# A change to a kernel

A Trainium2 kernel in Tile. Each change is traced through the code before it is run; then its result is given, and at the end why.

## The reference

~~~python
import math
import jax, jax.numpy as jnp
from jax import lax
import numpy as np
D_MODEL = 1024
BATCH = 1
SEQ = 2048
DEPTH = 1
N_MEM = 256
D_MIX = D_MODEL
RET_WIDTH = D_MIX // 2
RET_HEADS = 4
RET_HEAD_DIM = RET_WIDTH // RET_HEADS
POOL_WIDTH = D_MIX - RET_WIDTH
POOL_WINDOWS = (2, 4, 8, 16)
POOL_GROUP = POOL_WIDTH // len(POOL_WINDOWS)
IN_COLS = 4 * RET_WIDTH + POOL_WIDTH
CHUNK = 128
ROPE_BASE = 10000.0
XA_HEADS = 4
XA_HEAD_DIM = D_MODEL // XA_HEADS
D_FF = ((8 * D_MODEL // 3 + 255) // 256) * 256
CONV_WIDTH = 3
EPS = 1e-6
kernel_name = "hybrid_retention_pool_trunk"
def rmsnorm(x, g):
    x32 = x.astype(jnp.float32)
    y = x32 * lax.rsqrt(jnp.mean(x32 * x32, axis=-1, keepdims=True) + EPS)
    return (y * g.astype(jnp.float32)).astype(x.dtype)
def rope(t, positions):
    dh = t.shape[-1]
    inv_freq = jnp.exp(-math.log(ROPE_BASE) * jnp.arange(0, dh, 2, dtype=jnp.float32) / dh)
    ang = positions.astype(jnp.float32)[..., None] * inv_freq
    cos = jnp.cos(ang)[:, :, None, :].astype(t.dtype)
    sin = jnp.sin(ang)[:, :, None, :].astype(t.dtype)
    t1, t2 = jnp.split(t, 2, axis=-1)
    return jnp.concatenate([t1 * cos - t2 * sin, t2 * cos + t1 * sin], axis=-1)
def retention(q, k, v, positions):
    B, S, _ = q.shape
    H, Dh = RET_HEADS, RET_HEAD_DIM
    dt = q.dtype
    N = S // CHUNK
    q = rope(q.reshape(B, S, H, Dh), positions)
    k = rope(k.reshape(B, S, H, Dh), positions) * (Dh ** -0.5)
    v = v.reshape(B, S, H, Dh)
    def to_chunks(t):
        return t.reshape(B, N, CHUNK, H, Dh).transpose(0, 3, 1, 2, 4)
    qc, kc, vc = to_chunks(q), to_chunks(k), to_chunks(v)
    lg = jnp.log1p(-jnp.exp2(-5.0 - jnp.arange(H, dtype=jnp.float32)))
    idx = jnp.arange(CHUNK, dtype=jnp.float32)
    diff = idx[:, None] - idx[None, :]
    dmat = jnp.where(diff >= 0, jnp.exp(lg[:, None, None] * jnp.maximum(diff, 0.0)), 0.0).astype(dt)
    zeta = jnp.exp(lg[:, None] * (CHUNK - 1 - idx)).astype(dt)
    xi = jnp.exp(lg[:, None] * (idx + 1.0)).astype(dt)
    chunk_decay = jnp.exp(lg * CHUNK).astype(dt)
    scores = jnp.einsum('bhnid,bhnjd->bhnij', qc, kc) * dmat[:, None]
    intra = jnp.einsum('bhnij,bhnjv->bhniv', scores, vc)
    kv = jnp.einsum('bhnjd,bhnjv->nbhdv', kc * zeta[:, None, :, None], vc)
    def step(state, kv_n):
        return state * chunk_decay[None, :, None, None] + kv_n, state
    _, states_before = lax.scan(step, jnp.zeros((B, H, Dh, Dh), dt), kv)
    cross = jnp.einsum('bhnid,nbhdv->bhniv', qc, states_before) * xi[:, None, :, None]
    return (intra + cross).transpose(0, 2, 3, 1, 4).reshape(B, S, H, Dh)
def head_rmsnorm(y, g):
    B, S, H, Dh = y.shape
    y32 = y.astype(jnp.float32)
    y32 = y32 * lax.rsqrt(jnp.mean(y32 * y32, axis=-1, keepdims=True) + EPS)
    return (y32.reshape(B, S, H * Dh) * g.astype(jnp.float32)).astype(y.dtype)
def pool_mixer(u, w, scale):
    B, S, _ = u.shape
    u32 = u.astype(jnp.float32)
    cs = jnp.cumsum(u32, axis=1)
    t1 = jnp.arange(1, S + 1, dtype=jnp.int32)
    groups = []
    for gi, wlen in enumerate(POOL_WINDOWS):
        c = cs[:, :, gi * POOL_GROUP:(gi + 1) * POOL_GROUP]
        lower = jnp.concatenate([jnp.zeros((B, wlen, POOL_GROUP), jnp.float32), c[:, :S - wlen]], axis=1)
        count = jnp.minimum(t1, wlen).astype(jnp.float32)[None, :, None]
        mean = (c - lower) / count
        groups.append(mean - u32[:, :, gi * POOL_GROUP:(gi + 1) * POOL_GROUP])
    pooled = jnp.stack(groups, axis=2).astype(u.dtype)
    out = jnp.einsum('bsgc,gcd->bsgd', pooled, w).reshape(B, S, POOL_WIDTH)
    return out * scale
def cross_attn(h, mem_n, wq, wkv, wo):
    B, S, _ = h.shape
    q = (h @ wq).reshape(B, S, XA_HEADS, XA_HEAD_DIM)
    k, v = jnp.split(mem_n @ wkv, 2, axis=-1)
    k = k.reshape(B, N_MEM, XA_HEADS, XA_HEAD_DIM)
    v = v.reshape(B, N_MEM, XA_HEADS, XA_HEAD_DIM)
    s = jnp.einsum('bshd,bmhd->bhsm', q, k).astype(jnp.float32) * (XA_HEAD_DIM ** -0.5)
    p = jax.nn.softmax(s, axis=-1).astype(v.dtype)
    o = jnp.einsum('bhsm,bmhd->bshd', p, v).reshape(B, S, D_MODEL)
    return o @ wo
def conv_glu_ffn(h, w_up, conv_w, conv_b, w_down):
    a = h @ w_up
    S = a.shape[1]
    a1 = jnp.pad(a, ((0, 0), (1, 0), (0, 0)))[:, :S]
    a2 = jnp.pad(a, ((0, 0), (2, 0), (0, 0)))[:, :S]
    c = conv_w[0] * a2 + conv_w[1] * a1 + conv_w[2] * a + conv_b
    gate, val = jnp.split(c, 2, axis=-1)
    return (jax.nn.silu(gate) * val) @ w_down
def setup_inputs(seed: int = 0) -> dict:
    key = jax.random.key(seed)
    ks = jax.random.split(key, 24)
    def nrm(k, shape, scale):
        return jax.random.normal(k, shape, jnp.float32) * scale
    L = DEPTH
    x = nrm(ks[0], (BATCH, SEQ, D_MODEL), 1.0)
    mem = nrm(ks[1], (BATCH, N_MEM, D_MODEL), 1.0)
    offs = jax.random.randint(ks[2], (BATCH, 1), 0, 1024, dtype=jnp.int32)
    positions = (offs + jnp.arange(SEQ, dtype=jnp.int32)[None, :]).astype(jnp.int32)
    return {
        "x": x,
        "mem": mem,
        "positions": positions,
        "mix_norm_g": 1.0 + nrm(ks[3], (L, D_MODEL), 0.02),
        "w_in": nrm(ks[4], (L, D_MODEL, IN_COLS), D_MODEL ** -0.5),
        "ret_gn_g": 1.0 + nrm(ks[5], (L, RET_WIDTH), 0.02),
        "pool_w": nrm(ks[6], (L, len(POOL_WINDOWS), POOL_GROUP, POOL_GROUP), POOL_GROUP ** -0.5),
        "pool_scale": 0.5 + nrm(ks[7], (L, POOL_WIDTH), 0.1),
        "w_out": nrm(ks[8], (L, D_MIX, D_MODEL), (2.0 * D_MIX) ** -0.5),
        "xa_norm_g": 1.0 + nrm(ks[9], (L, D_MODEL), 0.02),
        "mem_norm_g": 1.0 + nrm(ks[10], (D_MODEL,), 0.02),
        "xa_wq": nrm(ks[11], (L, D_MODEL, D_MODEL), D_MODEL ** -0.5),
        "xa_wkv": nrm(ks[12], (L, D_MODEL, 2 * D_MODEL), D_MODEL ** -0.5),
        "xa_wo": nrm(ks[13], (L, D_MODEL, D_MODEL), (2.0 * D_MODEL) ** -0.5),
        "ffn_norm_g": 1.0 + nrm(ks[14], (L, D_MODEL), 0.02),
        "ffn_w_up": nrm(ks[15], (L, D_MODEL, 2 * D_FF), D_MODEL ** -0.5),
        "ffn_conv_w": nrm(ks[16], (L, CONV_WIDTH, 2 * D_FF), CONV_WIDTH ** -0.5),
        "ffn_conv_b": nrm(ks[17], (L, 2 * D_FF), 0.01),
        "ffn_w_down": nrm(ks[18], (L, D_FF, D_MODEL), (2.0 * D_FF) ** -0.5),
        "final_norm_g": 1.0 + nrm(ks[19], (D_MODEL,), 0.02),
    }
def reference(x, mem, positions, mix_norm_g, w_in, ret_gn_g, pool_w, pool_scale, w_out,
              xa_norm_g, mem_norm_g, xa_wq, xa_wkv, xa_wo, ffn_norm_g, ffn_w_up,
              ffn_conv_w, ffn_conv_b, ffn_w_down, final_norm_g):
    mem_n = rmsnorm(mem, mem_norm_g)
    R = RET_WIDTH
    for l in range(DEPTH):
        h = rmsnorm(x, mix_norm_g[l])
        proj = h @ w_in[l]
        q, k, v, g, u = jnp.split(proj, [R, 2 * R, 3 * R, 4 * R], axis=-1)
        y_ret = jax.nn.silu(g) * head_rmsnorm(retention(q, k, v, positions), ret_gn_g[l])
        y_pool = pool_mixer(u, pool_w[l], pool_scale[l])
        x = x + jnp.concatenate([y_ret, y_pool], axis=-1) @ w_out[l]
        x = x + cross_attn(rmsnorm(x, xa_norm_g[l]), mem_n, xa_wq[l], xa_wkv[l], xa_wo[l])
        x = x + conv_glu_ffn(rmsnorm(x, ffn_norm_g[l]), ffn_w_up[l], ffn_conv_w[l],
                             ffn_conv_b[l], ffn_w_down[l])
    return rmsnorm(x, final_norm_g)
_drawn_inputs = setup_inputs
def setup_inputs(seed=0):
    import zlib
    import numpy as np
    out = dict(_drawn_inputs(seed))
    spreads = {}
    factors = {'mix_norm_g': 4.544,
     'ret_gn_g': 8.0,
     'xa_norm_g': 8.0,
     'mem_norm_g': 8.0,
     'ffn_norm_g': 15.086,
     'ffn_conv_b': 30.091,
     'final_norm_g': 8.057}
    for name, (base, spread) in spreads.items():
        noise = np.random.default_rng([zlib.crc32(name.encode()), seed]).standard_normal(out[name].shape)
        drawn = base * np.exp(spread * noise) if base else spread * noise
        out[name] = __import__('jax').numpy.asarray(drawn.astype(out[name].dtype))
    for name, factor in factors.items():
        out[name] = (out[name] * factor).astype(out[name].dtype)
    return out
~~~

## The kernel

This version passes the check below. Parts that the changes do not touch are left out, as marked.

~~~python
import bisect
import collections
import math
import random
from contextlib import ExitStack
import concourse.bass as bass
import concourse.tile as tile
from concourse import mybir
from concourse._compat import with_exitstack
F32 = mybir.dt.float32
F32R = mybir.dt.float32r
F16 = mybir.dt.float16
# ... lines 13 to 17 left out
P = 128
D = 1024
KT = D // P
SEQ = 2048
NMEM = 256
T = 1024
SUB = 512
NB = SEQ // T
# ... lines 26 to 34 left out
TOP, TOP4 = 15, 13
# ... lines 36 to 49 left out
class Arena:
    def __init__(self, width):
        self.width, self.at, self.freed, self.clock, self.low = width, [], {}, 1, 1 << 30
        self.tiles = []
    def add(self, t, slots):
        self.tiles.append(t)
        for i in range(slots):
            self.freed[len(self.at)] = 0
            self.at.append((len(self.tiles) - 1, i))
# ... lines 59 to 63 left out
    def take(self, n=1, far=False):
        far = len(self.tiles) - 1 if far or n >= 8 else 0
        best = None
        for i in self.freed:
            w, c = self.at[i]
            if n == 1 or (n == 2 and i + 1 in self.freed and self.at[i + 1][0] == w) or (c % n == 0 and self.whole(i, n)):
                split = w > 0 and (n < 8 and self.whole(i, 8)) + (n < 4 and self.whole(i, 4))
                key = (w != far, split, max(self.freed[i + j] for j in range(n)), i)
                if best is None or key < best:
                    best = key
        assert best is not None, f"no room for {n} of {len(self.freed)}"
        i = best[-1]
        for j in range(n):
            del self.freed[i + j]
        self.low = min(self.low, len(self.freed))
        return Region(self, i, n)
class Region:
    def __init__(self, arena, first, n):
        self.arena, self.first, self.n = arena, first, n
        t, c = arena.at[first]
# ... lines 84 to 86 left out
        self.h = self.r.bitcast(F16) if t.dtype == F32 else None
    def pair(self, j=0, w=SUB):
        at = 2 * SUB * j
        return self.h[:, at : at + w], self.h[:, at + w : at + 2 * w]
    def free(self):
        for j in range(self.n):
            assert self.first + j not in self.arena.freed
            self.arena.freed[self.first + j] = self.arena.clock
            self.arena.clock += 1
# ... lines 96 to 109 stand in the diff
        n *= c
    return n
class Operand:
    def __init__(self, a, rings):
        b = a.bass_ap
        t = b.tensor
        self.name, self.dtype = t.name, str(b.dtype).split(".")[-1]
        self.ap = [(int(s), int(c)) for s, c in b.ap]
        self.off, self.n = int(b.offset), _count(self.ap)
        self.dram_row = rings["dram"].get(t.name)
        self.dram = self.dram_row is not None or type(t).__name__ != "Tile"
# ... lines 121 to 125 left out
    def keys(self):
# ... lines 127 to 129 left out
        if self.dram:
# ... lines 131 to 140 left out
        at = [self.off % self.row]
# ... lines 142 to 180 left out
        self.before, self.behind = {}, {}
# ... lines 182 to 208 left out
    lines, at = collections.defaultdict(Times), {}
# ... lines 210 to 221 left out
        at[v] = t
    return at
def ordered(tc, rings):
    nodes, last, readers = [], {}, collections.defaultdict(list)
    users, turns = collections.defaultdict(list), collections.defaultdict(list)
    for ins in tc.nc.cur_bb.bb.instructions:
# ... lines 228 to 231 left out
        for a in v.reads + v.outs:
            if a.ring is not None and a.name not in users:
                tag, bufs = a.ring
                turns[tag].append(a.name)
# ... lines 236 to 241 left out
            users[a.name].append(v)
# ... lines 243 to 247 left out
        for k in rk:
            readers[k].append(v)
# ... lines 250 to 255 left out
        nodes.append(v)
# ... lines 257 to 274 left out
    def moved(seed, rank, at):
        rnd = random.Random(seed)
        line = sorted((at[v], v.step) for v in nodes if v.engine == "PE")
        gaps = [(b, b - a - w) for (a, w), (b, _) in zip(line, line[1:]) if b - a - w > 50]
        mid = rnd.choices([g for g, _ in gaps], [w for _, w in gaps])[0] + rnd.uniform(-0.8, 0.2) * SPAN
# ... lines 280 to 284 left out
    rank, at = again(forwards(latest))
    for seed in MOVES:
        rank, at = moved(seed, rank, at)
    before = {}
# ... lines 289 to 296 left out
        before[v.engine] = v
@with_exitstack
def trunk(ctx, tc, xT, memT, pos, w_qkgu, w_v, wkv, wqT, wo, wout_r, wout_p, poolT, w_up, w_dn, vecs, consts, outT):
    nc = tc.nc
    pe, act, dve, pool, sp = nc.tensor, nc.scalar, nc.vector, nc.gpsimd, nc.sync
# ... lines 302 to 309 left out
    S = Arena(SUB)
# ... lines 311 to 314 left out
    sp.dma_start(vc, vecs)
# ... lines 316 to 320 left out
    mixg, xag, memg, ffng, fing = (vec(KT) for _ in range(5))
    pscale, gng = vec(4), vec(4)
    cw_at = o
    cw = [vec(2 * NF) for _ in range(3)]
# ... lines 325 to 331 left out
    dmat = [cst(P) for _ in range(HEADS)]
# ... lines 333 to 336 left out
    turns = {"dram": {}}
    def dram(name, shape):
        t = drp.tile(shape, F32, tag=name, name=name)
        turns["dram"][t.name] = math.prod(shape[shape.index(P) + 1 :])
        return t
# ... lines 342 to 349 left out
        dve.memset(more[:, 0:1], 0.0)
        S.add(more, 2 * n)
    X1d = dram("X1d", [NB, KT, P, T])
    X2d = dram("X2d", [NB, KT, P, T])
    Yd = dram("Yd", [KT, P, T])
    Gd = dram("Gd", [NB, NF, P, T])
    Md = dram("Md", [2, KT, P, SUB])
    VWd = dram("VWd", [KT, P, KT, P])
    rope_d = dram("rope_d", [NB, 3, P, SUB])
# ... lines 359 to 364 stand in the diff
    WDd = dram("WDd", [3, KT // 2, 7, P, SUB])
    state = tile_of("state", [P, HEADS, P])
    halo = tile_of("halo", [P, EARLY + LATE, 2, 2])
    phalo = tile_of("phalo", [P, 4, 16])
    ones = tile_of("ones", [P, P])
    ones16 = tile_of("ones16", [P, P], BF16)
    sq = tile_of("sq", [P, 320])
    sq_at = [0]
    scl_t = tile_of("scl_t", [P, 400])
# ... lines 374 to 381 left out
    def counts(n=1):
        sq_at[0] += n
        assert sq_at[0] <= 320
        return sq[:, sq_at[0] - n : sq_at[0]]
    rings = {"mm": [0, 1, 2, 3], "aux": [4, 5, 6], "side": [7]}
    def bank(kind):
        i = rings[kind].pop(0)
        rings[kind].append(i)
        return ring(psp.tile([P, SUB], F32, tag=f"bank{i}", name=nm(kind)), f"bank{i}", 1)
    SUM_ENG, SQ_ENG = dve, dve
    def mmps():
        return bank("mm")
# ... lines 394 to 405 left out
    def stt(out, a, s, b, op0=ALU.mult, op1=ALU.add):
        dve.scalar_tensor_tensor(out=out, in0=a, scalar=s, in1=b, op0=op0, op1=op1)
    def bcast(v, n):
        return v.rearrange("p (a o) -> p a o", o=1).to_broadcast([P, v.shape[1], n])
    def squared(src, col):
        junk = S.take()
        act.activation(junk.f[:, : src.shape[-1]], src, AF.Square, accum_out=col)
        junk.free()
    def power(cols, top):
        s, inv = column(), column()
        e, b = small(1), ring(smp.tile([P, 1], BF16, tag="sb", name=nm("sb"), bufs=4), "sb", 4)
        if cols.shape[1] > 1:
            with nc.allow_low_precision("a bound within one part in 256"):
                dve.reduce_sum(out=b, in_=cols, axis=AX.X)
        else:
            dve.tensor_copy(b, cols)
        ps = bank("side")[:, :1]
        pe.matmul(ps, ones16, b, start=True, stop=True)
        ts(dve, e.bitcast(I32), ps.bitcast(I32), 24, ALU.logical_shift_right)
        ts(dve, s.bitcast(I32), e.bitcast(I32), -float(1 << 23), ALU.mult, float((189 + top) << 23), ALU.add)
        ts(dve, inv.bitcast(I32), e.bitcast(I32), float(1 << 23), ALU.mult, float((65 - top) << 23), ALU.add)
        return s, inv
    def high(src, hi, scale=None):
        if scale is None:
            act.activation(hi, src, AF.Copy)
        else:
            act.activation(hi, src, AF.Identity, scale=scale)
    def low(src, hi, lo, scale=None):
        if scale is None:
            tt(dve, lo, src, hi, ALU.subtract)
        else:
            stt(lo, src, scale, hi, ALU.mult, ALU.subtract)
    def cut(src, pr, scale=None):
        high(src, pr[0], scale)
        low(src, *pr, scale)
    def passes(ps, lhs, rhs, start, stop, more=False):
        (lh, ll), (rh, rl) = lhs, rhs
        pe.matmul(ps, lh, rh, start=start, stop=False, skip_group_check=more)
        pe.matmul(ps, lh, rl, start=False, stop=False, skip_group_check=more)
        pe.matmul(ps, ll, rh, start=False, stop=stop, skip_group_check=more)
    def load(src, far=False):
        r = S.take(far=far)
        sp.dma_start(r.f[:, : src.shape[-1]], src)
        return r
    def rsqrt(y, v):
        t = small(v.shape[1])
        ts(dve, y.bitcast(I32), v.bitcast(I32), -0.5, ALU.mult, 1597463007.0, ALU.add)
        for _ in range(3):
            tt(dve, t, y, y, ALU.mult)
            stt(t, t, -0.5, v, ALU.mult, ALU.mult)
            stt(y, t, 1.5, y, ALU.add, ALU.mult)
    def stats(sums, kind="side"):
        cols = [ap[:, t * P : (t + 1) * P] for ap in sums for t in range(ap.shape[1] // P)]
        n = len(cols)
        ps = bank(kind)
        for t, ap in enumerate(cols):
# ... lines 462 to 473 left out
        ps = bank(kind)[:, :n]
# ... lines 475 to 477 left out
    def tokens_norm(acc, out, scale=1.0):
        y = stats([r.f for r in acc])
        for r in acc:
# ... lines 481 to 486 left out
        for s in range(NS):
            ps = spread(ds[s])
            r = S.take()
            act.activation(r.f, ps, AF.Copy, scale=scale)
            out.append(r)
            yield
    def squares(n, src, acc, eng):
        if n == 0:
            act.activation(acc, src, AF.Square)
        else:
            q = S.take()
            act.activation(q.f, src, AF.Square)
            tt(eng, acc, acc, q.f, ALU.add)
            q.free()
    behind, sides = [iter(())], []
    def finish():
        for _ in behind[0]:
            pass
    def beside(gen, rate=1.0, after=0):
        sides.append([gen, rate, -after * rate])
    def drain(gen=None):
        for s in list(sides):
            if gen is None or s[0] is gen:
                for _ in s[0]:
                    pass
                sides.remove(s)
# ... lines 513 to 521 left out
    scales = {}
    waiting, loaded, ready = [], [], []
    def begin():
        key, srcs, top = waiting.pop(0)
        raw = [load(src) for src in srcs]
# ... lines 527 to 532 left out
    def fetch():
        if not loaded:
            begin()
        key, raw, c, top = loaded.pop(0)
        if c is not None:
            scales[key] = power(c, top)
        up, inv = scales[key]
# ... lines 540 to 544 left out
    def want(key, srcs, top=TOP):
        waiting.append((key, srcs, top))
# ... lines 547 to 552 left out
    def unit(key, rhs, evac, extra=None, ahead=1, order=range(4)):
        while not ready:
            fetch()
        k0, hs, inv = ready.pop(0)
# ... lines 557 to 561 left out
        if extra is not None:
            both = column()
            tt(dve, both, inv, extra, ALU.mult)
            inv = both
        ps = [mmps() for _ in range(NS)]
# ... lines 567 to 582 left out
    def folded_weights():
# ... lines 584 to 595 left out
        raws, first = [], []
        for h in range(2):
            raws.append(S.take(2))
            sp.dma_start(raws[h].f.rearrange("p (k m) -> p k m", m=NMEM), memT.rearrange("(k p) m -> p k m", p=P)[:, 4 * h : 4 * h + 4])
            if h == 0:
                first = [load(flat(wkv[0])[:, i * SUB : (i + 1) * SUB]) for i in range(2)]
        sp.dma_start(cs_t, consts)
        for h in range(2):
# ... lines 604 to 609 left out
            if h == 0:
# ... lines 611 to 616 left out
                first = hs
# ... lines 618 to 637 left out
        def project(n, hs=None):
            hs = hs or pairs_of(flat(wkv[n]))
            ps = mmps()[:, :NMEM]
            for k in range(KT):
                w = [hs[k // 4].r[:, i * SUB + (k % 4) * P : i * SUB + (k % 4 + 1) * P] for i in range(2)]
                passes(ps, w, (mh[:, k], ml[:, k]), k == 0, k == KT - 1)
# ... lines 644 to 646 left out
        def row_pairs(src):
            u = FD.take(2)
            for i in range(2):
                r = load(src[:, i * SUB : (i + 1) * SUB])
# ... lines 651 to 653 left out
        def keep(dst, t, n):
            sp.dma_start(dst, t.f.rearrange("p (n c) -> p n c", n=n))
# ... lines 656 to 660 left out
        begun = [project(0, first)]
        norm = memory_norm()
        next(norm)
        begun.append(project(1))
        next(norm)
        begun.append(project(2))
# ... lines 667 to 685 left out
        for h in range(HEADS):
            dp = [row_pairs(wqT[(2 * h + dt) * P : (2 * h + dt + 1) * P, :]) for dt in range(2)]
            for k2 in range(KT // 2):
                ps = bank("side")
                for j in range(2):
                    for dt in range(2):
                        k = 2 * k2 + j
                        w = [dp[dt].r[:, i * T + k * P : i * T + (k + 1) * P] for i in range(2)]
                        passes(ps[:, j * NMEM : (j + 1) * NMEM], w, (kp4[:, 2 * h + dt, 0], kp4[:, 2 * h + dt, 1]), dt == 0, dt == 1)
                t = S.take()
                for j in range(2):
                    k = 2 * k2 + j
                    act.activation(t.f[:, j * NMEM : (j + 1) * NMEM], ps[:, j * NMEM : (j + 1) * NMEM], AF.Identity, scale=xag[:, k : k + 1])
                squared(t.f, mq[:, 4 * h + k2 : 4 * h + k2 + 1])
                keep(Md[h // 2, 2 * k2 : 2 * k2 + 2, :, (h % 2) * NMEM : (h % 2 + 1) * NMEM].rearrange("k p m -> p k m"), t, 2)
# ... lines 701 to 704 left out
            if h == HEADS - 1:
                kk.free()
                scales["M"] = power(mq, TOP4)
            yield
        for h in range(HEADS):
            dp = [row_pairs(wo[(2 * h + dt) * P : (2 * h + dt + 1) * P, :]) for dt in range(2)]
            for mt in range(2):
                for nh in range(2):
                    ps = bank("side")
                    for dt in range(2):
                        lh = [vp4[:, 2 * h + dt, i, mt * P : (mt + 1) * P] for i in range(2)]
                        w = [dp[dt].r[:, i * T + nh * SUB : i * T + (nh + 1) * SUB] for i in range(2)]
                        passes(ps, lh, w, dt == 0, dt == 1)
                    t, at = S.take(), 4 * h + 2 * mt + nh
                    if nh:
                        act.activation(t.f, ps, AF.Identity, scale=rn[:, mt : mt + 1])
                    else:
                        ts(dve, t.f, ps, rn[:, mt : mt + 1], ALU.mult)
                    squared(t.f, vwq[:, at : at + 1])
                    keep(tiles4(VWd, nh, 2 * h + mt), t, 4)
# ... lines 725 to 728 left out
            if h == HEADS - 1:
                vv.free()
                got = power(vwq, TOP4)
                ts(dve, got[1], got[1], 2.0**-PROB, ALU.mult)
                for j in range(KT // 2):
                    scales["vw", j] = got
# ... lines 735 to 737 left out
        sp.dma_start(r3, poolT.rearrange("g p c -> p g c"))
# ... lines 739 to 742 left out
        for g in range(4):
            u = row_pairs(wout_p[g])
            for nh in range(2):
                ps = bank("side")
                lh = [pw.r[:, i * SUB + g * P : i * SUB + (g + 1) * P] for i in range(2)]
                passes(ps, lh, [u.r[:, i * T + nh * SUB : i * T + (nh + 1) * SUB] for i in range(2)], True, True)
                t = S.take()
                act.activation(t.f, ps, AF.Copy)
                keep(tiles4(WPd, nh, g), t, 4)
# ... lines 752 to 755 left out
    gains = {}
    def gain(name, g, top):
        c = counts()
        junk = S.take()
        act.activation(junk.f[:, :KT], g, AF.Square, accum_out=c)
        junk.free()
        s, inv = power(c, top - 5)
        out = column(KT)
        ts(dve, out, g, s, ALU.mult)
# ... lines 765 to 776 stand in the diff
                    keep[k, s] = x
                yield
        yield from tokens_norm(acc, rb)
        fours = [{} for _ in range(4)]
        for i in range(2 * KT):
            j, h, s = (i % 8 // 2, i // 8, i % 2) if keep else (i // 4, i // 2 % 2, i % 2)
# ... lines 783 to 792 stand in the diff
        for r in rb:
            r.free()
        if keep is not None:
            rest.append(fours)
    def sums_of(four, j, xc):
        return seven(four, keeper(xc, j, far=True), (1, 2, 4, 6))
    def x_sums(rest, xc):
        for fours in rest:
            for j in range(4):
                yield from sums_of(fours[j], j, xc)
        rest.clear()
    def rope_tables(b):
# ... lines 805 to 807 left out
        for s in range(NS):
            at = b * T + s * SUB
            sp.dma_start(pi[64 * s : 64 * s + 64], pos[0:1, at : at + SUB].to_broadcast([64, SUB]))
        A, B1, B2, S_, N_ = (S.take() for _ in range(5))
# ... lines 812 to 827 left out
        stt(sm, b1, r20[0] * 2.0**-20, b3)
        stt(sm, b2, r8[0] * 2.0**-8, sm)
# ... lines 830 to 835 left out
        stt(sm, n, -tau[0], sm)
        for i in (1, 2):
            yield
            stt(a, b1, r20[i] * 2.0**-20, a)
            stt(a, b2, r8[i] * 2.0**-8, a)
            stt(a, n, -tau[i], a)
# ... lines 842 to 845 left out
        for i in range(3):
            stt(sm, n, -tau[i], sm)
# ... lines 848 to 852 left out
        act.activation(b1, sm, AF.Sin, scale=-1.0)
        stt(n, sm, -1.0, sm, ALU.mult, ALU.max)
        act.activation(sm, n, AF.Sin, bias=half_pi, scale=-1.0)
        N_.free()
        for i, r in enumerate((S_, B1, B2)):
            sp.dma_start(rope_d[b, i], r.f)
            r.free()
        yield
    def rope_block(b):
        out = []
        for s in range(NS):
            rows = slice(64 * s, 64 * s + 64)
            c, n = S.take(), S.take()
            for hf in range(2):
                to = slice(64 * hf, 64 * hf + 64)
                sp.dma_start(c.f[to], rope_d[b, 0][rows])
                sp.dma_start(n.f[to], rope_d[b, 1 + hf][rows])
# ... lines 870 to 903 stand in the diff
            gs[g][s] = e or S.take()
            act.activation(gs[g][s].f, src, AF.Silu, scale=iv)
        return take
    def heads_of(b, qk, cs):
        def take(g, s, src, e, iv):
            finish()
            if not cs:
                cs.extend(rope_block(b))
            c, sn = cs[s]
            t, d = S.take(), e or S.take()
            for lo in (0, 64):
                to, at = slice(lo, lo + 64), slice(64 - lo, 128 - lo)
                act.activation(t.f[to], src[at], AF.Identity, scale=iv[at])
            tt(dve, t.f, t.f, sn.f, ALU.mult)
            stt(d.f, src, iv, c.f, ALU.mult, ALU.mult)
            tt(dve, d.f, d.f, t.f, ALU.add)
            t.free()
            qk[g][s] = d
        return take
    def retention(b, h, qkg, v, mix, col):
        q, k, gs = qkg
        st = state[:, h]
        def part(ap, c):
            return ap[:, c * P : (c + 1) * P]
        def four(ap):
            return ap.rearrange("p (c i) -> p c i", c=4)
        class Half:
            def __init__(self, s):
                self.s = s
# ... lines 933 to 939 stand in the diff
                    pe.matmul(part(sc, c), self.ch(k, c), self.ch(q, c), start=True, stop=True)
                for c in range(4):
                    pe.transpose(part(kt, c), self.ch(k, c), ident)
                self.pr, self.kn = S.take(), S.take()
                dm = dmat[h].rearrange("p (o i) -> p o i", o=1).to_broadcast([P, 4, P])
                tt(dve, four(self.pr.f), four(sc), dm, ALU.mult)
                act.activation(self.kn.f, kt, AF.Identity, scale=zeta[:, h : h + 1])
            def states(self):
                self.kv = aux()
                for c in range(4):
                    pe.matmul(part(self.kv, c), part(self.kn.f, c), self.vch(c), start=True, stop=True)
                self.cur = [None if b == 0 and self.s == 0 else st]
                for c in range(3):
                    nxt = part(self.kn.f, c)
                    if self.cur[c] is None:
                        dve.tensor_copy(nxt, part(self.kv, c))
                    else:
                        stt(nxt, self.cur[c], decay[h], part(self.kv, c))
                    self.cur.append(nxt)
            def values(self):
                y = aux()
                for c in range(4):
                    pe.matmul(part(y, c), part(self.pr.f, c), self.vch(c), start=True, stop=self.cur[c] is None)
                    if self.cur[c] is not None:
                        pe.matmul(part(y, c), self.ch(q, c), self.cur[c], start=False, stop=True)
                stt(st, self.cur[3], decay[h], part(self.kv, 3))
                for c in range(4):
                    act.activation(part(self.pr.f, c), part(y, c), AF.Square, accum_out=ss[:, 4 * self.s + c : 4 * self.s + c + 1])
                act.activation(self.kn.f, y, AF.Copy)
            def mixed(self):
                mt = aux()
                for c in range(4):
                    act.activation(part(self.kn.f, c), part(self.kn.f, c), AF.Identity, scale=ss[:, 4 * self.s + c : 4 * self.s + c + 1])
                for c in range(4):
                    pe.transpose(part(mt, c), part(self.kn.f, c), ident)
                t = mix[h, self.s] = self.pr
                stt(t.f, mt, gng[:, h : h + 1], gs[self.s].f, ALU.mult, ALU.mult)
                squared(t.f, col[:, 2 * h + self.s : 2 * h + self.s + 1])
# ... lines 978 to 985 left out
        a.values()
# ... lines 987 to 990 left out
        c.values()
# ... lines 992 to 1000 left out
    def pools_of(b, groups, mix, col):
        held = {}
        def take(i, s, src, e, iv):
            u = S.take(2)
            act.activation(u.f[:, 16 : 16 + SUB], src, AF.Identity, scale=iv)
            if e is not None:
                e.free()
            held[i, s] = u
            if (i, 0) in held and (i, 1) in held:
                for s in range(NS):
                    pooled(groups[i], s, held[i, s])
            elif s == 0:
                pooled(groups[i], s, u)
                held.pop((i, s))
                held[i, 0] = None
        def pooled(g, s, u):
# ... lines 1017 to 1019 left out
            bufs = [S.take(2) for _ in range(2 if g else 1)]
# ... lines 1021 to 1036 left out
            else:
                stt(out.f, d, 1.0 / w, cur, ALU.mult, ALU.subtract)
            squared(out.f, col[:, 8 + 2 * g + s : 8 + 2 * g + s + 1])
# ... lines 1040 to 1042 left out
    def mix_tokens(mix, col, scale, xc, far):
        scale.append(power(col, TOP4))
        yield
        for j in range(4):
            yield from seven({(h, s): mix[j + 4 * h, s] for h in range(2) for s in range(NS)}, keeper(xc, j, scale[0][0], far))
    def attention_tokens(b, xc):
        rb = []
        yield from tokens_norm(acc1[b], rb, float(1 << NORMED))
        for j in range(4):
            four = {}
            for h in range(2):
                for s in range(NS):
                    d = four[h, s] = load(X1d[b, j + 4 * h][:, s * SUB : (s + 1) * SUB])
                    tt(dve, d.f, d.f, rb[s].f, ALU.mult)
                    yield
            yield from seven(four, keeper(xc, j))
        for r in rb:
            r.free()
    def score_weights(M):
        for i in range(7):
            for j in range(4):
                M[i, j] = load(MCd[j, i])
            yield
    def attention(X, M, prob):
        scl, nscl = column(), column()
        ts(dve, scl, scales["M"][1], 2.0 ** -(NORMED + 4), ALU.mult)
        ts(dve, nscl, scales["M"][1], -(2.0 ** -(NORMED + 4)), ALU.mult)
        todo = collections.deque()
        def softmax(e, src):
            mx, sm = small(2), small(2)
            dve.reduce_max(out=mx, in_=src.rearrange("p (h m) -> p h m", h=2), axis=AX.X)
# ... lines 1074 to 1094 left out
        for t in range(4):
            bank_of, e = {}, [None] * 4
            for i in range(7):
# ... lines 1098 to 1101 left out
                for j in range(4):
                    x2 = [a[:, t * P : (t + 1) * P] for a in X[i, j].pair()]
# ... lines 1104 to 1143 left out
        for _ in range(7):
# ... lines 1145 to 1150 left out
    def keeper(xc, j, scale=None, far=False):
# ... lines 1152 to 1155 left out
    def seven(four, keep, which=range(7)):
# ... lines 1157 to 1184 left out
    pending, later, sums, clock, due_at = [], [], [], [0], []
# ... lines 1186 to 1192 left out
    class Member:
        def __init__(self, key, loads, halves, blocks, source=None, sink=None):
# ... lines 1195 to 1215 left out
        def make(self, i):
            w = self.n * P
            if i == 0:
                self.weigh()
            if self.source is not None:
                self.made[i] = S.take()
                sp.dma_start(self.made[i].f[:, :w], self.source[i][:, :w])
                return
            a11, a12, a21, a22 = (self.raw[k].f[:, :w] for k in ((0, 0), (0, 1), (1, 0), (1, 1)))
            if i == 1:
                tt(SUM_ENG, a21, a21, a22, ALU.add)
            elif i == 2:
                tt(SUM_ENG, a11, a21, a11, ALU.subtract)
            elif i == 4:
                tt(SUM_ENG, a21, a22, a11, ALU.subtract)
            elif i == 5:
                tt(SUM_ENG, a12, a12, a11, ALU.subtract)
            self.made[i] = S.take()
            cut((a11, a21, a11, a12, a21, a12, a22)[i], self.made[i].pair(w=w), self.up)
            if self.sink is not None:
                sp.dma_start(self.sink[i][:, :w], self.made[i].f[:, :w])
            for k in {4: [(1, 0)], 5: [(0, 1), (0, 0)], 6: [(1, 1)]}.get(i, ()):
                self.raw[k].free()
# ... lines 1239 to 1334 left out
        def __init__(self, at, b, tiles, take, then=None, **kept):
# ... lines 1336 to 1356 left out
        def __init__(self, key, b, j, loads, src, dst, acc, extra=None, **kept):
# ... lines 1358 to 1369 left out
            def take(q, ps):
                y = self.y[q].f
                stt(y, ps, self.inv, y)
# ... lines 1373 to 1383 left out
    class Down(Member):
# ... lines 1385 to 1394 left out
            def take(q, ps):
                y = Y[b, self.j, q].f
                if self.at == 0 and i in (0, 1, 2, 6):
                    act.activation(y, ps, AF.Identity, scale=self.inv2)
                else:
                    stt(y, ps, self.inv2, y)
# ... lines 1401 to 1455 left out
        def norm(self):
            rb, done = [], list(sums)
            sums.clear()
            def steps():
                yield from tokens_norm(done, rb)
                for n in range(KT):
                    for s in range(NS):
                        t = load(Yd[n][:, s * SUB : (s + 1) * SUB])
                        yield
                        tt(dve, t.f, t.f, rb[s].f, ALU.mult)
                        sp.dma_start(self.outputs(n, s), t.f)
# ... lines 1467 to 1469 left out
            beside(steps(), 1.0)
        def norm_half(self, s):
            ps = spread(diagonals(stats([sums[s].f], "mm"), spare.pop()), "mm")
# ... lines 1473 to 1475 left out
        def last_outputs(self, s, ps, r):
            for n in range(KT):
# ... lines 1478 to 1482 left out
                (act if n % 2 else sp).dma_start(self.outputs(n, s), v)
# ... lines 1484 to 1493 left out
    def down_tokens(b, at, k0, halves, xc):
        c = gsq[b][:, k0 : k0 + 2 * halves]
        gscale[b, at] = power(c, TOP4)
        yield
        for j in range(halves):
            four = {}
            for g in range(2):
                for s in range(NS):
                    four[g, s] = load(Gd[b, k0 + j + g * halves][:, s * SUB : (s + 1) * SUB])
            yield
            yield from seven(four, keeper(xc, j, gscale[b, at][0]))
    class Round:
        def __init__(self, members, free, prep=None, n=None):
            self.members, self.free, self.prep, self.n = members, free, prep, n
    def run(rounds, xcs_of, first=FIRST, ahead=AHEAD):
        items = [(r, m, i) for r, rd in enumerate(rounds) for m in rd.members for i in range(7)]
        members = [m for rd in rounds for m in rd.members]
        made, fetched = 0, 0
        for at, (r, m, i) in enumerate(items):
            rd = rounds[r]
            if m is rd.members[0] and i == 0:
                if rd.prep is not None:
                    drain(rd.prep)
                if r + 1 < len(rounds) and rounds[r + 1].prep is not None:
                    beside(rounds[r + 1].prep, rounds[r + 1].n)
            while made < len(items) and made <= max(at + (AHEAD_DOWN if isinstance(m, Down) else ahead), first):
                _, m2, i2 = items[made]
                while fetched < len(members) and (not m2.raw or (fetched <= members.index(m2) + 1 and i2 >= 3)):
                    members[fetched].fetch()
                    fetched += 1
                m2.make(i2)
                made += 1
# ... lines 1526 to 1532 left out
        drain()
    def kept(f):
        return WUd[f if f < EARLY else f - NF + EARLY + LATE]
    gsq = [counts(NF) for _ in range(NB)]
    gscale, took, Y, spare = {}, {}, {}, []
    X, XA, XC = ([{} for _ in range(NB)] for _ in range(3))
    mix, mcol, XM = ([{} for _ in range(NB)] for _ in range(3))
    mscale = [[] for _ in range(NB)]
    acc1, acc2 = ([[None] * NS for _ in range(NB)] for _ in range(2))
    prob = [{} for _ in range(NB)]
    def project_inputs(b, v, hook):
        kept = lambda at: {"source" if b else "sink": WId[at]}
# ... lines 1545 to 1555 left out
        for p in range(2):
            gs = [[None] * NS for _ in range(2)]
            members.append(In(2 + p, b, (8 + 2 * p, 9 + 2 * p), gates_of(gs), **kept(2 + p)))
            members += [head(2 * p + g, [[None] * NS for _ in range(2)], gs[g]) for g in range(2)]
        run([Round(members, [b])], [X], 4, 4)
    def output_member(b, j, **kept):
        loads = [[flat(wout_r[2 * j + g]), flat(WPd[2 * j + g])] for g in range(2)]
        return Out("out", b, j, loads, lambda n, s: x_tile(b, n, s), X1d, acc1[b], lambda: mscale[b][0][1], **kept)
    def value_member(b, j, **kept):
        loads = [halves_of(VWd[2 * j + g], 4) for g in range(2)]
        return Out("vw", b, j, loads, lambda n, s: X1d[b, n][:, s * SUB : (s + 1) * SUB], X2d, acc2[b], **kept)
    def score_member(j):
        return Member("M", [[Md[g, j], Md[g, j + 4]] for g in range(2)], 4, [], sink=MCd[j])
    def weights_of(members):
        for m in members:
            m.ahead = lambda: None
            m.fetch()
            for _ in range(3):
                yield
            for i in range(7):
                m.make(i)
                m.made[i].free()
# ... lines 1578 to 1580 left out
    class Strip:
        def __init__(self, region, j):
            self.region, self.j = region, j
        def pair(self):
            return self.region.pair(self.j)
        def free(self):
            if self.j == 3:
                self.region.free()
    def attend(b):
        xc = {(i, j): Strip(prob[b][i], j) for i in range(7) for j in range(4)}
        run([Round([value_member(b, j, source=VCd[j]) for j in range(KT // 2)], [b])], [{b: xc}], 4, 4)
    todo = folded_weights()
# ... lines 1593 to 1631 stand in the diff
    project_inputs(1, v, lambda h: None)
    M = {}
# ... lines 1634 to 1640 stand in the diff
    beside(score_weights(M), 0.25)
    project_outputs(0)
    beside(attention_tokens(0, XA[0]), 1.8)
    project_outputs(1)
    for b in range(NB):
        if b:
            beside(weights_of([Up(f, [0], sink=kept(f)) for f in range(EARLY)]), 1.4)
        else:
            beside(weights_of([value_member(0, j, sink=VCd[j]) for j in range(KT // 2)]), 1.4)
        last = attention(XA[b], M, prob[b])
        for r in XA[b].values():
            r.free()
        beside(last, 2.0)
        if b:
            for r in M.values():
                r.free()
            beside(mlp_tokens(0, XC[0]), 1.8)
        else:
            beside(attention_tokens(1, XA[1]), 1.8)
        drain(last)
        attend(b)
    rings.update(mm=[0, 1, 2, 3, 4, 5, 6], side=[7])
    def rounds():
        both = list(range(NB))
        out, xcs = [], []
        def add(members, free, prep=None, n=None, xc=XC):
            out.append(Round(members, free, prep, n))
            xcs.append(xc)
        early, late = range(EARLY), range(NF - LATE, NF)
        parts = list(enumerate(((0, 3), (6, 4), (14, 4))))
        def down_weights():
            for at, (k0, n) in parts:
                for j in range(KT // 2):
                    m = Down(0, j, at, k0, n, sink=WDd[at, j])
                    m.fetch()
                    for _ in range(3):
                        yield
                    for i in range(7):
                        m.make(i)
                        m.made[i].free()
# ... lines 1681 to 1684 left out
        add([Up(f, [0], sink=kept(f)) for f in late], [0], down_weights(), 0.52)
        add([Up(f, [1], source=kept(f)) for f in late], [1])
        for b in both:
            for at, (k0, n) in parts:
                xc = {}
                rate = (8 * n + 2) / (7 * len(out[-1].members))
                add([Down(b, j, at, k0, n, source=WDd[at, j]) for j in range(KT // 2)], [b], down_tokens(b, at, k0, n, xc), rate, {b: xc})
# ... lines 1692 to 1694 left out
_INS = ["xT", "memT", "pos", "w_qkgu", "w_v", "wkv", "wqT", "wo", "wout_r", "wout_p", "poolT", "w_up", "w_dn", "vecs", "consts"]
def _constants():
# ... lines 1697 to 1702 left out
    for h in range(HEADS):
        cols.append(np.where(causal, np.exp(-lg[h] * (i + 1.0))[:, None] * dh, 0.0))
# ... lines 1705 to 1713 left out
    cols.append(np.broadcast_to(1.0 / np.arange(1.0, 17.0), (P, 16)))
    return np.concatenate([c.astype(np.float32) for c in cols], axis=1)
def _layout(inputs):
    import numpy as np
    a = {k: np.asarray(v) for k, v in inputs.items()}
    def tiles(w):
        k, n = w.shape
        return w.reshape(k // P, P, n // P, P).transpose(2, 1, 0, 3)
    def cols(v):
        return v.reshape(-1, P).T
    w_in, w_out = a["w_in"][0], a["w_out"][0]
    r = HEADS * P
    per = [cols(a[n].reshape(-1)) for n in ("mix_norm_g", "xa_norm_g", "mem_norm_g", "ffn_norm_g", "final_norm_g", "pool_scale", "ret_gn_g")]
    per += [cols(a["ffn_conv_w"][0, j]) for j in range(3)] + [cols(a["ffn_conv_b"][0])]
    got = {
        "xT": a["x"][0].T,
# ... lines 1730 to 1736 stand in the diff
        "wout_r": tiles(w_out[:r]),
        "wout_p": w_out[r:].reshape(4, P, D),
        "poolT": a["pool_w"][0].transpose(0, 2, 1),
        "w_up": tiles(a["ffn_w_up"][0]),
        "w_dn": tiles(a["ffn_w_down"][0]),
        "vecs": np.concatenate(per, axis=1),
        "consts": _constants(),
    }
    return {k: np.ascontiguousarray(v) for k, v in got.items()}
def kernel(**inputs):
# ... lines 1747 to 1751 left out
    args = [nc.dram_tensor(n, arrays[n].shape, mybir.dt.from_np(arrays[n].dtype), kind="ExternalInput").ap() for n in _INS]
    args.append(nc.dram_tensor("outT", (D, SEQ), F32, kind="ExternalOutput").ap())
# ... lines 1754 to 1757 left out
~~~

## The check

Each version is built for the chip and then run in the instruction-level simulator with its race detector on. The run must end, and the outputs must be finite and agree with the reference within bounds. A version can fail by a data race, a semaphore race, a deadlock, NaN or inf, wrong values, a read of memory that it has not written, or a refusal by the build. The simulator fills memory that was never written with NaN and refuses most reads of bytes that still belong to an earlier tile. Tile gives a tile its slot at its first write; tiles of one tag take their slots in the order in which the code first writes them, while other ready work may be reordered; a deadlock over slots is found when the kernel is built.

## Change 1, to the kernel above

~~~diff
--- before.py
+++ after.py
@@ -96,14 +96,7 @@
 BYTES = {"float32": 4, "float32r": 4, "float16": 2, "bfloat16": 2, "int32": 4}
 LANES = 64
 SPAN, SHIFTS = 60e3, (150, 400, 1200)
-MOVES = (
-    10000, 10001, 10002, 10003, 10009, 10013, 10014, 10015, 10016, 10017, 10018, 10021, 10023,
-    10025, 10026, 10028, 10029, 10030, 10031, 10033, 10034, 10037, 10038, 10039, 10040, 10043,
-    10048, 10055, 10059, 10066, 10069, 10070, 10072, 10075, 10077, 10085, 10087, 10088, 10089,
-    10090, 10094, 10107, 10110, 10112, 10114, 10121, 10122, 10125, 10135, 10139, 10148, 10150,
-    10155, 10157, 10172, 10202, 10206, 10208, 10212, 10214, 10224, 10228, 10250, 10264, 10265,
-    10270, 10271, 10274, 10315, 10332, 10334, 10338, 10345,
-)
+MOVES = ()
 def _count(ap):
     n = 1
     for _, c in ap[1:]:
@@ -359,6 +352,7 @@
     WPd = dram("WPd", [KT, P, 4, P])
     VCd = dram("VCd", [KT // 2, 7, P, SUB])
     MCd = dram("MCd", [KT // 2, 7, P, SUB])
+    Vd = dram("Vd", [2, 7, P, SUB])
     WId = dram("WId", [KT, 7, P, SUB])
     WOd = dram("WOd", [KT // 2, 7, P, SUB])
     WUd = dram("WUd", [EARLY + LATE, 7, P, SUB])
@@ -765,12 +759,12 @@
         gains[name] = out, inv
     def x_tile(b, k, s):
         return xT[k * P : (k + 1) * P, b * T + s * SUB : b * T + (s + 1) * SUB]
-    def x_block(b, xc, xv, rest, keep=None):
+    def x_block(b, xc, rest, keep=None):
         acc, rb = [S.take() for _ in range(NS)], []
         for k in range(KT):
             for s in range(NS):
                 x = load(x_tile(b, k, s))
-                squares(k, x.f, acc[s].f, pool if b == 0 else dve)
+                squares(k, x.f, acc[s].f, dve)
                 if keep is None:
                     x.free()
                 else:
@@ -783,10 +777,9 @@
             k = j + 4 * h
             fours[j][h, s] = x = keep[k, s] if keep else load(x_tile(b, k, s))
             stt(x.f, x.f, gains["mix"][0][:, k : k + 1], rb[s].f, ALU.mult, ALU.mult)
-            r = xv[k, s] = S.take(far=True)
-            cut(x.f, r.pair())
             if (h, s) != (0, 1):
-                xc[(0, None, 3, 5)[2 * h + s], j] = r
+                r = xc[(0, None, 3, 5)[2 * h + s], j] = S.take(far=True)
+                cut(x.f, r.pair())
             yield
             if keep is None and i % 4 == 3:
                 yield from sums_of(fours[j], j, xc)
@@ -870,34 +863,51 @@
             out.append((c, n))
         return out
     def value_weights():
-        raw = [load(w_v[k]) for k in range(KT)]
-        if "v" not in scales:
-            c = counts(KT)
-            for k in range(KT):
-                squared(raw[k].f, c[:, k : k + 1])
-            scales["v"] = power(c, TOP)
-        out = []
-        for r in raw:
-            out.append(S.take(far=True))
-            cut(r.f, out[-1].pair(), scales["v"][0])
-            r.free()
-        return out
-    def values(b, X, wp):
+        if "v" in scales:
+            out = [[S.take(far=True) for _ in range(2)] for _ in range(7)]
+            for i in range(7):
+                for g in range(2):
+                    sp.dma_start(out[i][g].f, Vd[g, i])
+            return out
+        ms = [Member("v", [[w_v[j, g, h] for h in range(2)] for g in range(2)], 4, [], sink=Vd[j]) for j in range(2)]
+        c = counts(8)
+        for n, m in enumerate(ms):
+            for g, h in ((0, 0), (1, 0), (1, 1), (0, 1)):
+                m.raw[g, h] = load(m.loads[g][h])
+            for i, r in enumerate(m.raw.values()):
+                squared(r.f, c[:, 4 * n + i : 4 * n + i + 1])
+        scales["v"] = power(c, TOP4)
+        for i in range(7):
+            for m in ms:
+                m.make(i)
+        return [[m.made[i] for m in ms] for i in range(7)]
+    def values(b, X, W):
         inv = column()
         tt(dve, inv, scales["v"][1], gains["mix"][1], ALU.mult)
-        v = [S.take() for _ in range(KT)]
-        for t0 in range(0, KT, 2):
-            ps = [mmps() for _ in range(2)]
-            for h in range(2):
-                for t in (t0, t0 + 1):
-                    for k in range(4 * h, 4 * h + 4):
-                        x2 = [a[:, t % 4 * P : (t % 4 + 1) * P] for a in X[k, t // 4].pair()]
-                        passes(ps[t - t0], x2, wp[k].pair(), k == 0, k == KT - 1)
+        v, w = {}, 2 * P
+        for p in range(2):
+            bank_of = {}
+            for i in range(7):
+                at = "ABACABA"[i]
+                if i in (0, 1, 3):
+                    bank_of[at] = mmps()
+                ps = bank_of[at]
+                for c in range(2):
+                    t = 2 * p + c
+                    for j in range(4):
+                        x2 = [a[:, t * P : (t + 1) * P] for a in X[i, j].pair()]
+                        w2 = [a[:, j % 2 * w : (j % 2 + 1) * w] for a in W[i][j // 2].pair()]
+                        passes(ps[:, c * w : (c + 1) * w], x2, w2, j == 0 and i in (0, 1, 3), j == 3, i in (2, 4, 5, 6))
+                q = (0, 3, 1, 0, 3, 1, 2)[i]
+                if i in (0, 1, 2, 6):
+                    v[p, q] = S.take()
+                    act.activation(v[p, q].f, ps, AF.Identity, scale=inv)
+                else:
+                    stt(v[p, q].f, ps, inv, v[p, q].f)
+                if p:
+                    for r in W[i]:
+                        r.free()
                 step()
-            for t in (t0, t0 + 1):
-                act.activation(v[t].f, ps[t - t0], AF.Identity, scale=inv)
-        for u in wp:
-            u.free()
         return v
     def gates_of(gs):
         def take(g, s, src, e, iv):
@@ -933,7 +943,7 @@
             def ch(self, r, c):
                 return part(r[self.s].f, c)
             def vch(self, c):
-                return part(v[4 * self.s + c].f, h)
+                return part(v[c // 2, h // 2 * 2 + self.s].f, 2 * (c % 2) + h % 2)
             def scores(self):
                 sc, kt = aux(), aux()
                 for c in range(4):
@@ -1593,39 +1603,35 @@
     def folded(n):
         for _ in range(n):
             next(todo, None)
-    first, XV = {}, [{} for _ in range(NB)]
+    first = {}
     rest = []
     gain("mix", mixg, TOP4)
     gain("ffn", ffng, TOP4)
-    block = x_block(0, X[0], XV[0], rest, first)
+    block = x_block(0, X[0], rest, first)
     for n in range(2 * KT):
         folded(1)
         for _ in range(2):
             next(block, None)
     for _ in block:
         pass
-    def project_values(b, rate):
-        sums = x_sums(rest, X[b])
-        beside(sums, rate)
-        v = values(b, XV[b], value_weights())
-        drain(sums)
-        for j in range(4):
-            XV[b][j, 1].free()
-        return v
+    def project_values(b):
+        for _ in x_sums(rest, X[b]):
+            pass
+        return values(b, X[b], value_weights())
     mcol[0], mcol[1] = counts(16), counts(16)
     beside(rope_tables(0), 2.0)
     beside(todo, 0.55)
-    v = project_values(0, 3.5)
+    v = project_values(0)
     def opened(h):
         if h == 0:
             drain(todo)
             released("FD", NFD)
-            beside(x_block(1, X[1], XV[1], rest), 1.2)
+            beside(x_block(1, X[1], rest), 1.2)
     project_inputs(0, v, opened)
     beside(rope_tables(1))
-    v, old = project_values(1, 1.0), v
+    v, old = project_values(1), v
     finish()
-    for r in old:
+    for r in old.values():
         r.free()
     beside(weights_of([output_member(0, j, sink=WOd[j]) for j in range(KT // 2)] + [score_member(j) for j in range(4)]), 1.3)
     beside(mix_tokens(mix[0], mcol[0], mscale[0], XM[0], False), 0.6)
@@ -1634,7 +1640,7 @@
     def mixed():
         for _ in behind[0]:
             yield
-        for r in v:
+        for r in v.values():
             r.free()
         yield from mix_tokens(mix[1], mcol[1], mscale[1], XM[1], True)
     beside(mixed(), 1.6)
@@ -1730,7 +1736,7 @@
         "memT": a["mem"][0].T,
         "pos": a["positions"],
         "w_qkgu": np.concatenate([tiles(w_in[:, : 2 * r]), tiles(w_in[:, 3 * r :])], axis=0),
-        "w_v": w_in[:, 2 * r : 3 * r].reshape(KT, P, r),
+        "w_v": w_in[:, 2 * r : 3 * r].reshape(2, 2, 2, P, 2, r // 2).transpose(1, 4, 0, 3, 2, 5).reshape(2, 2, 2, P, r),
         "wkv": tiles(a["xa_wkv"][0]),
         "wqT": a["xa_wq"][0].T,
         "wo": a["xa_wo"][0],
~~~

### Trace

**1. Hunks in order.**
- `MOVES = ()`: the list of seeds for `moved` becomes empty.
- `Vd = dram("Vd", [2, 7, P, SUB])`: new DRAM tile.
- `x_block`: loses `xv`; squares accumulate on `dve`; `(h, s) == (0, 1)` is no longer cut into a region.
- `value_weights`: two `Member`s of seven forms each, sunk to `Vd`, reloaded for b=1.
- `values`: seven-product scheme, PSUM tiles from `mmps()`, each shared by two column halves `c`.
- `vch`: new index into `v`.
- Driver: `project_values` runs the sums first; `old` and `v` are dicts.
- `_layout`: `w_v` becomes [2, 2, 2, 128, 512].

**2. MOVES.** Does anything index an empty tuple? `for seed in MOVES:` runs zero trips, and `rank, at` keep the result of `again(forwards(latest))`. Only the schedule changes.

**3. Vd.** `dram` computes the row as `prod(shape[shape.index(P)+1:])`, with P at index 2, so the row is 512. `make` writes `self.sink[i][:, :w]` with w = 4*128 = 512, and `sink=Vd[j]` for j = 0, 1. The b=1 read is `Vd[g, i]`, g = 0, 1, which is the same [member, form] order. All 14 blocks are written in the b=0 call, before `"v" in scales` can be true. Vd is a Tile DRAM tile, so the write-to-read order is tracked. Closed.

**4. x_block.** The index `(0, None, 3, 5)[2*h+s]` gives (0,0)→0, (1,0)→3, (1,1)→5. (0,1) is skipped by the guard. `seven(..., (1, 2, 4, 6))` makes the other forms, so X[i, j] has 28 keys once `x_sums` has run; for b=1 `sums_of` runs inside the block. `run` ends in `drain()`, so block 1 is complete before `project_values(1)`. The squares move to VectorE reads and writes SBUF, which is legal. Closed.

**5. Layout of w_v.** The contraction index splits as a0*512 + a1*256 + a2*128 + p, and the output as g*256 + m. The transpose `(1, 4, 0, 3, 2, 5)` yields [a1, g, a0, p, a2, m]. So `w_v[j, g, h]` holds contraction tiles 4h + 2j + a2 with columns a2*256 + m. `values` takes `W[i][j // 2]` and the slice `j % 2 * w` with w = 256. For j = 3 this is member 1, second half, tile 3 (+4h). x_block uses `k = j + 4 * h`. They agree.

**6. Forms in make.** `raw[g, h]` has g as output half and h as contraction half. i=0: A11. i=1: S1 = A21+A22. i=2: S2 = S1−A11. i=3: A12. i=4: A22−S2 = A11−A21. i=5: A12−S2. i=6: A22. These are Winograd's left factors; the body of `seven` is left out, but its indices 1, 2, 4, 6 fit the right factors. `weigh` is left out; `scales["v"]` is set before `make`. Raw keys (0,0), (1,0), (1,1), (0,1) are all present, and `make` frees them at 4, 5 and 6.

**7. Algebra of values, assuming perfect accumulation.** The banks follow `"ABACABA"`. A = P(0), then +P(2), +P(4), +P(6). B = P(1), then +P(5). C = P(3). The q list `(0, 3, 1, 0, 3, 1, 2)` gives q0 = P0+P3, q1 = (P0+P2)+(P1+P5), q3 = P1+(P0+P2+P4), q2 = P0+P2+P4+P6. These are the four Winograd blocks. The scheme needs A to still hold P0 when i=2 starts, and B to hold P1 when i=5 starts.

**8. vch.** Head h=3, s=1, c=2: `v[1, 3]`, part 2*0+1 = 1. In `values` t = 2p+c' = 2, c' = 0, and columns 128..255 of output half 1 are head 3. Correct.

**9. PSUM bits, by hand.** Does each half keep its partial sum across i? The call is `passes(ps[:, c * w : (c + 1) * w], x2, w2, j == 0 and i in (0, 1, 3), j == 3, i in (2, 4, 5, 6))`, and `passes` starts with `pe.matmul(ps, lh, rh, start=start, ...)`. The tile is [128, 512] F32, one 2 KiB bank; each output covers 128 partitions and 256 columns.

p=0, i=0, bank A:
- c=0, j=0: start=True. The Trainium skill's PSUM page says that the first matmul of a group clears written bits over the whole 2 KiB bank in the quadrants it writes, however few columns it covers. Columns 0..255 get their bits set; j=1..3 accumulate. Columns 0..255 hold P0.
- c=1, j=0: start=True again, since the condition has no `c`. The bits of all 512 columns are cleared, then 256..511 are set. Data in 0..255 stays, its bits clear.

i=2, bank A again, start=False:
- c=0, j=0, first pass: bits of 0..255 are clear, so the matmul overwrites. P0 is gone; later passes add, leaving P2 alone.
- c=1: bits of 256..511 are set, so it adds and holds P0+P2, correct.

**10. Could something restore the bits?** Between i=0 and i=2 come the ACT read of A and the i=1 matmuls in another bank. A read changes no bits, and the page says ScalarE and VectorE accesses never set them. `skip_group_check` is true only for i in (2, 4, 5, 6); it only silences a check. No memset with start-free matmuls stands here. The old `values` gave each token tile its own full bank, so one start per bank was enough; the reopened half-bank is new.

**11. Middle and last trips.** Bank B: i=1 c=1 clears the c=0 half; at i=5, c=0 overwrites P1 with P5. Bank A at i=4 and i=6 adds onto P2. For c=0:
- q0 = P0+P3, right (read after i=0, and C is read once).
- q1 = P2+P5, lacking P0 and P1.
- q3 = P1+P2+P4, lacking P0.
- q2 = P2+P4+P6, lacking P0.

p=1 repeats it. Thus token chunks t=0 and 2 have wrong v in three of four blocks, in both batches of tokens. The missing terms are whole products, of the size of the answer, and finite.

**12. Effect.** v feeds `states` and `values` of retention, then head norm, gates and w_out. The head norm rescales but does not repair the direction, so `y_ret` is wrong for many tokens and the state carries the error on.

**13. Space and order.** W takes 14 regions against 8, after the sums rather than beside them; the Arena sizes are left out, so no total can be formed. An assertion "no room" stays possible. W regions are freed at p=1 only, after their last use. `v` has 8 entries as before.

**14. Weighing.** The loss of partial sums in step 9 happens on every schedule, since Tile keeps queue order between matmuls into one bank of one tile, and PE writes land in issue order. A refusal for space is merely possible. The forecast is a completed run with finite but wrong outputs, caused by the second `start` in each shared bank.

Verdict before the run: it gives wrong values (chance of passing: 10 in 100).

### Result

The version gave wrong values.

~~~text
output 0 (1, 2048, 1024): relative error 7.710e-01 (under 2e-2 is asked for); farthest at (0, 1610, 998): 23.062068939208984 for -18.807777404785156
~~~

## Trying a fix

Steps 9 to 11 found this: a finite relative error of 7.710e-01. Token 1610 is row 586 of block 1, so s=1, t=0, whose `v[0, 1]` and `v[0, 3]` lost products. The repair tried here is to start each shared bank once, at `c == 0`, and let `c == 1` overwrite on cleared bits.

~~~diff
--- before.py
+++ after.py
@@ -898,5 +898,5 @@
                         x2 = [a[:, t * P : (t + 1) * P] for a in X[i, j].pair()]
                         w2 = [a[:, j % 2 * w : (j % 2 + 1) * w] for a in W[i][j // 2].pair()]
-                        passes(ps[:, c * w : (c + 1) * w], x2, w2, j == 0 and i in (0, 1, 3), j == 3, i in (2, 4, 5, 6))
+                        passes(ps[:, c * w : (c + 1) * w], x2, w2, c == 0 and j == 0 and i in (0, 1, 3), j == 3, c > 0 or i in (2, 4, 5, 6))
                 q = (0, 3, 1, 0, 3, 1, 2)[i]
                 if i in (0, 1, 2, 6):
~~~

The only start clears all 512 columns; half 1 then overwrites first and adds later, and both halves keep their bits through i=6. The group flag marks the second half as a continuation, as i=2 already does. The risk is a reorder putting half 1 before the start; retention's `y`, with several starts and later additions in one bank, already needs that order and passed. Space is unchanged, and the failing run completed. A hidden second error in left-out lines remains possible. Chance of passing: 85 in 100.

The patched version passed the check.

The passing run confirms that one start per shared bank keeps both halves' sums. The patch cures the fault: the start flag itself changed, and the added `c > 0` goes to `skip_group_check`, which only silences a group check and marks nothing as a continuation; it was not tested alone. It adds no wait and keeps the seven-product scheme, the shared banks and the empty `MOVES`. No other printed place resumes a half-bank group after a second start; the patched version was not run on a chip.

## Why change 1 failed

The deciding rule is the Trainium skill's PSUM page: a start clears bits, not data, over the whole bank in the quadrants written. Before the change each token tile had a bank to itself, so its start had no neighbour to clear.

The page measured this overwrite on trn2, with no error raised, so the same wrong sums are to be expected on a chip.

The trace in hindsight. The forecast was right. Step 9 decided it, with step 10 excluding anything that restores the bits and step 11 giving the lost terms. Recounted: 14 `Vd` blocks, 28 X keys, 14 W regions against 8, and the four c=0 sums all hold. Step 3 is loose in one clause: `scales["v"]` is set before the `make` calls that write the blocks, and the order holds because `"v" in scales` is next tested in the b=1 call.

The finished run settles the doubt of step 13: the build found room. Steps 6 and 13 rested partly on left-out lines (`weigh`, `seven`, Arena sizes); the patched version keeps that scheme, and its pass bears it out. Step 12's effect on retention was reasoned, and fits the size of the error.

To carry over. When a change leaves two accumulation groups on disjoint columns open at once in one PSUM bank and quadrant, check that only the first matmul issued there carries the start flag, or that the region is zeroed first and no matmul carries it. A second start clears the first group's bits, and its next accumulating matmul overwrites the partial sum.
